# A change to a kernel

A Trainium2 kernel in Tile for eight cores. Each change is traced through the code before it is run; then its result is given, and at the end why.

## The inputs

From the reference program:

~~~python
D_MODEL = 2048
BATCH = 1
SEQ = 512
DEPTH = 1
CHUNK = 64
SSM_WIDTH = D_MODEL // 2
SSM_GROUP = 16
SSM_GROUPS = SSM_WIDTH // SSM_GROUP
SSM_STATE = 64
SSM_DT_MIN = 0.001
SSM_DT_MAX = 0.1
GDN_HEADS = 8
GDN_DK = 128
GDN_DV = 128
GDN_KDIM = GDN_HEADS * GDN_DK
GDN_VDIM = GDN_HEADS * GDN_DV
GDN_CONV_CH = 2 * GDN_KDIM + GDN_VDIM
CONV_WIDTH = 4
GDN_DT_MIN = 0.001
GDN_DT_MAX = 0.1
GDN_A_MAX = 16.0
FFN_HIDDEN = -(-8 * D_MODEL // (3 * 256)) * 256
IN_SIZES = (SSM_WIDTH, GDN_KDIM, GDN_KDIM, GDN_VDIM, GDN_VDIM, GDN_HEADS, GDN_HEADS, D_MODEL, D_MODEL)
PROJ_IN = sum(IN_SIZES)
DEEPNORM_ALPHA = (2 * DEPTH) ** 0.25
DEEPNORM_BETA = (8 * DEPTH) ** -0.25
LN_EPS = 1e-5
NORM_EPS = 1e-6
kernel_name = 'hybrid_s5_gdn_deepnorm_adaln'
_first_inputs = setup_float32
_narrow_inputs = setup_float32
~~~

The reference program's inputs, by name, type and shape, before any split over the cores:

~~~text
x: bfloat16 [1, 512, 2048]
c: bfloat16 [1, 2048]
w_ada: bfloat16 [1, 2048, 12288]
b_ada: bfloat16 [1, 12288]
w_in: bfloat16 [1, 2048, 9232]
ssm_lam_re: bfloat16 [1, 64, 64]
ssm_lam_im: bfloat16 [1, 64, 64]
ssm_log_dt: bfloat16 [1, 64]
ssm_b_re: bfloat16 [1, 64, 64, 16]
ssm_b_im: bfloat16 [1, 64, 64, 16]
ssm_c_re: bfloat16 [1, 64, 16, 64]
ssm_c_im: bfloat16 [1, 64, 16, 64]
ssm_d: bfloat16 [1, 1024]
ssm_w_glu: bfloat16 [1, 1024, 1024]
ssm_b_glu: bfloat16 [1, 1024]
gdn_conv_w: bfloat16 [1, 4, 3072]
gdn_a_log: bfloat16 [1, 8]
gdn_dt_bias: bfloat16 [1, 8]
gdn_norm_w: bfloat16 [1, 128]
w_up_ssm: bfloat16 [1, 1024, 2048]
w_up_gdn: bfloat16 [1, 1024, 2048]
w_mix_out: bfloat16 [1, 2048, 2048]
ln1_g: bfloat16 [1, 2048]
ln1_b: bfloat16 [1, 2048]
ffn_w_in: bfloat16 [1, 2048, 11264]
ffn_w_out: bfloat16 [1, 5632, 2048]
ln2_g: bfloat16 [1, 2048]
ln2_b: bfloat16 [1, 2048]
~~~

## The kernel

This version passes the check below. Parts that the changes do not touch are left out, as marked.

~~~python
import numpy as np
import ml_dtypes
import concourse.bass as bass
from concourse import mybir
from concourse.kernels.custom_comms.mesh import tile_mesh_einops_device
BF = mybir.dt.bfloat16
I32 = mybir.dt.int32
F32 = mybir.dt.float32
AF = mybir.ActivationFunctionType
OP = mybir.AluOpType
RG = [list(range(8))]
ALPHA = 2.0 ** 0.25
LN_EPS = 1e-5
def input_shard_spec():
    s8 = ("core_a", "core_b", "hbm")
    return {
        "ssm_lam_re": (None, s8, None), "ssm_lam_im": (None, s8, None), "ssm_log_dt": (None, s8),
        "ssm_b_re": (None, s8, None, None), "ssm_b_im": (None, s8, None, None),
        "ssm_c_re": (None, s8, None, None), "ssm_c_im": (None, s8, None, None),
        "ssm_d": (None, s8), "ssm_w_glu": (None, None, s8), "ssm_b_glu": (None, s8),
        "gdn_a_log": (None, s8), "gdn_dt_bias": (None, s8),
        "w_up_ssm": (None, None, s8), "w_up_gdn": (None, None, s8), "w_mix_out": (None, s8, None),
        "ffn_w_out": (None, s8, None),
    }
def _constants():
    i = np.arange(128)
    ident = np.eye(128)
    negm = np.where(i[None, :] >= i[:, None], 0.0, -1e30)
    levels = []
# ... lines 30 to 36 left out
    for r in range(8):
        for t in range(16):
            for a in range(2):
                for h in range(2):
                    sel[r * 16 + t, a, h, h * 32 + a * 16 + t] = 1.0
    cb = np.concatenate([ident, negm, swap, bd, sel.reshape(128, 256)] + levels, axis=1)
    U = (i[:, None] <= i[None, :]).astype(np.float32)
    gm = ((i[:, None] // 16) == np.arange(8)[None, :]).astype(np.float32)
# ... lines 45 to 54 left out
    mult = np.tile(np.concatenate([np.arange(64), np.arange(9)])[None, :], (128, 1))
    cf = np.concatenate([U, gm, sg1, -sg1, pair, dif, mult], axis=1).astype(np.float32)
    return cb.astype(ml_dtypes.bfloat16), cf
def kernel(tc, ins, outs):
    nc = tc.nc
    pid = nc.partition_id()
    V, A, G, T = nc.vector, nc.scalar, nc.gpsimd, nc.tensor
    out = outs[0]
    x_in = ins["x"][0]
    cb_np, cf_np = _constants()
    cb_d = nc.inline_tensor(cb_np, name="const_bf")
    cf_d = nc.inline_tensor(cf_np, name="const_f32")
    def act(o, i, f, bias=0.0, scale=1.0):
        return A.activation(o, i, f, bias=bias, scale=scale)
    def tt(o, a, b, op, eng=None):
        return (eng or V).tensor_tensor(out=o, in0=a, in1=b, op=op)
    def ts(o, a, s1, op0, s2=None, op1=None, eng=None):
        kw = {} if op1 is None else {"op1": op1}
        return (eng or V).tensor_scalar(out=o, in0=a, scalar1=s1, scalar2=s2, op0=op0, **kw)
    def stt(o, a, s, b, op0, op1):
        return V.scalar_tensor_tensor(out=o, in0=a, scalar=s, in1=b, op0=op0, op1=op1)
    def after(inst, first):
        tc.add_manual_dep(inst.ins, first.ins.name,
                          mybir.DependencyInfo(mybir.DependencyClass.Sync, mybir.DependencyReason.DATA), reason="order of loads")
    def follow(inst, first):
        tc.add_manual_dep(inst.ins, first.ins.name,
                          mybir.DependencyInfo(mybir.DependencyClass.NoSync, mybir.DependencyReason.DATA), reason="order of issue")
    with tc.sbuf_pool(name="cst", bufs=1) as cp, tc.sbuf_pool(name="one", bufs=1) as sp, \
            tc.sbuf_pool(name="k16", bufs=1) as p16, tc.sbuf_pool(name="k4", bufs=1) as p4, \
            tc.psum_pool(name="pbig", bufs=2) as pb, tc.psum_pool(name="pfill", bufs=2) as pf, \
            tc.psum_pool(name="psm", bufs=4) as pm:
        def big():
            return pb.tile([128, 512], F32, name="big")
        def fill():
            return pf.tile([128, 512], F32, name="fill")
        def sm(dt=F32):
            return pm.tile([128, 512 if dt == F32 else 1024], dt, name="sm" if dt == F32 else "smb", tag="sm")
        def S16(i, name):
            return p16.tile([128, 8192], BF, name=name, tag=f"s{i}")
        def S8(i, name):
            return p16.tile([128, 4096], BF, name=name, tag=f"s{i}")
        def S4(i, name):
            return p4.tile([128, 2048], BF, name=name, tag=f"q{i}")
        A.preload_act_table_set("natural_log_exp_and_others")
        xs = S4(0, "xs")[0:64, :]
        nc.sync.dma_start(out=xs, in_=x_in[bass.ds(pid * 64, 64), :])
        ada_src = ins["w_ada"][0].rearrange("(p k) (j x) -> p k j x", p=128, j=6)
        ada = [None] * 3
        def load_ada(q, slot):
            ada[q] = S16(slot, "ada")[:].rearrange("p (k x) -> p k x", k=16)
            return [nc.sync.dma_start(out=ada[q][:, :, j * 256:(j + 1) * 256],
                                      in_=ada_src[:, :, 2 * q + j, bass.ds(pid * 256, 256)]) for j in range(2)]
        c_t = sp.tile([128, 16], BF, name="c_t")
        idt = cp.tile([128, 128], BF, name="idt")
        nc.sync.dma_start(out=idt[:], in_=cb_d[:, 0:128])
        nc.sync.dma_start(out=c_t[:], in_=ins["c"][0].rearrange("(p k) -> p k", k=16))
        load_ada(0, 0)
        cb = cp.tile([128, cb_np.shape[1]], BF, name="cb")
        ident = idt[:]
        negm = cb[:, 128:256]
        swapm = cb[:, 256:384]
# ... lines 116 to 118 left out
        cf = cp.tile([128, cf_np.shape[1]], F32, name="cf")
        U = cf[:, 0:128]
# ... lines 121 to 126 left out
        rows = sp.tile([11, 384], BF, name="rows")
        V.memset(rows[:], 0.0)
        nc.sync.dma_start(out=rows[0:6, 0:256], in_=ins["b_ada"][0].rearrange("(j x) -> j x", j=6)[:, bass.ds(pid * 256, 256)])
        nc.sync.dma_start(out=rows[6:7, 0:128], in_=ins["gdn_norm_w"][0:1, :])
        nc.sync.dma_start(out=rows[6:7, 128:256], in_=ins["ssm_b_glu"][0:1, :])
        nc.sync.dma_start(out=rows[6:7, 256:384], in_=ins["ssm_d"][0:1, :])
        nc.sync.dma_start(out=rows[7:11, :].rearrange("k (s c) -> k s c", s=3),
                          in_=ins["gdn_conv_w"][0].rearrange("k (s x) -> k s x", s=3)[:, :, bass.ds(pid * 128, 128)])
        nc.sync.dma_start(out=cf[:], in_=cf_d[:, :])
        nc.sync.dma_start(out=cb[:], in_=cb_d[:, :])
        W = ins["w_in"][0].rearrange("(k p) c -> p k c", p=128)
        wqu = S16(4, "wqkvu")
        wqkv = wqu[:, 0:6144].rearrange("p (s k c) -> p s k c", s=3, k=16)
        wu = wqu[:, 6144:8192].rearrange("p (k c) -> p k c", k=16)
        alog = sp.tile([128, 2], BF, name="alog")
        ldt = sp.tile([128, 8], BF, name="ldt")
        lam8 = sp.tile([8, 2, 128], BF, name="lam8")
        b1 = sp.tile([128, 8, 16], BF, name="b1")
        cc1 = sp.tile([128, 128], BF, name="cc1")
        G.dma_start(out=ldt[:], in_=ins["ssm_log_dt"][0:1, :].to_broadcast([128, 8]))
        for s, nm in enumerate(("ssm_lam_re", "ssm_lam_im")):
            G.dma_start(out=lam8[:, s, 0:64], in_=ins[nm][0])
        G.dma_start(out=b1[0:64], in_=ins["ssm_b_re"][0].rearrange("g p h -> p g h"))
        G.dma_start(out=b1[64:128], in_=ins["ssm_b_im"][0].rearrange("g p h -> p g h"))
        G.dma_start(out=cc1[:, 0:64], in_=ins["ssm_c_re"][0].rearrange("g o p -> (g o) p"))
        G.dma_start(out=cc1[:, 64:128], in_=ins["ssm_c_im"][0].rearrange("g o p -> (g o) p"))
        G.dma_start(out=alog[:, 0:1], in_=ins["gdn_a_log"][0:1, :].to_broadcast([128, 1]))
        G.dma_start(out=alog[:, 1:2], in_=ins["gdn_dt_bias"][0:1, :].to_broadcast([128, 1]))
        epst = cp.tile([128, 5], F32, name="epst")
        V.memset(epst[:, 0:1], LN_EPS)
        V.memset(epst[:, 1:2], 1e-6)
        V.memset(epst[:, 2:3], 1.28e-10)
        V.memset(epst[:, 3:4], float(np.pi / 2))
        V.memset(epst[:, 4:5], LN_EPS / (ALPHA * ALPHA))
        onesb = cp.tile([128, 1], BF, name="onesb")
        V.memset(onesb[:], 1.0)
        c128 = cp.tile([128, 128], BF, name="c128")
        V.memset(c128[:], 1.0 / 128)
        c13 = cp.tile([128, 128], BF, name="c13")
        V.memset(c13[:], 2.0 ** -13)
        onesf = cp.tile([128, 128], F32, name="onesf")
        V.memset(onesf[:], 1.0)
        st = sp.tile([64, 4, 6], F32, name="st")
        for k in range(4):
            V.bn_stats(out=st[:, k, :], in_=xs[:, k * 512:(k + 1) * 512])
        mv = sp.tile([64, 2], F32, name="mv")
        V.bn_aggr(out=mv[:], in_=st[:].rearrange("p a b -> p (a b)"))
        rs1 = sp.tile([64, 1], F32, name="rs1")
        act(rs1[:], mv[:, 1:2], AF.Ln, bias=epst[0:64, 0:1])
        act(rs1[:], rs1[:], AF.Exp, scale=-0.5)
        xh = S4(1, "xh")[0:64, :]
        ts(xh, xs, mv[:, 0:1], OP.subtract, rs1[:], OP.mult)
        psx = sm(BF)
        for k in range(16):
            T.transpose(psx[:, k * 64:(k + 1) * 64], xh[:, k * 128:(k + 1) * 128], ident[0:64, 0:64])
        xT = sp.tile([128, 16, 64], BF, name="xT")
        first = V.tensor_copy(xT[:].rearrange("p a b -> p (a b)"), psx[:])
        xg = S16(3, "xg")[:].rearrange("p (r k t) -> p r k t", r=8, k=16)
        tile_mesh_einops_device(tc, xg, xT[:], repeat="R p k f -> S p R k f", replica_groups=RG)
        cs_f = sp.tile([128, 16], F32, name="cs_f")
        ts(cs_f[:], c_t[:], -1.0, OP.mult, 80.0, OP.min)
        act(cs_f[:], cs_f[:], AF.Exp)
        ts(cs_f[:], cs_f[:], 1.0, OP.add)
        V.reciprocal(cs_f[:], cs_f[:])
        cs = sp.tile([128, 16], BF, name="cs")
        tt(cs[:], cs_f[:], c_t[:], OP.mult)
        psr = sm(BF)
        for b in range(3):
            T.transpose(psr[:, b * 12:b * 12 + 11], rows[:, b * 128:(b + 1) * 128], ident[0:11, 0:11])
        cols = sp.tile([128, 3, 11], F32, name="cols")
        V.tensor_copy(cols[:], psr[:, 0:36].rearrange("p (b j) -> p b j", b=3)[:, :, 0:11])
        mods = sp.tile([128, 6, 2], F32, name="mods")
        def mod_part(q):
            pmod = fill()
            for j in range(2):
                for b in range(2):
                    o = j * 2 + b
                    for k in range(16):
                        T.matmul(pmod[:, o:o + 1], lhsT=ada[q][:, k, j * 256 + b * 128:j * 256 + (b + 1) * 128],
                                 rhs=cs[:, k:k + 1], start=(k == 0), stop=(k == 15))
            tt(mods[:, 2 * q:2 * q + 2, :], pmod[:, 0:4].rearrange("p (j b) -> p j b", j=2),
               cols[:, 0:2, 2 * q:2 * q + 2].rearrange("p b j -> p j b"), OP.add)
        mod_part(0)
        modg = sp.tile([128, 8, 4], F32, name="modg")
        tile_mesh_einops_device(tc, modg[:], mods[:, 0:2, :].rearrange("p j b -> p (j b)"),
                                repeat="R p f -> S p R f", replica_groups=RG)
        sc1 = sp.tile([128, 8, 2], F32, name="sc1")
        ts(sc1[:], modg[:, :, 2:4], 1.0, OP.add)
        h = S16(6, "h")[:].rearrange("p (k t) -> p k t", k=16)
        for k in range(16):
            r, b = k // 2, k % 2
            o = h[:, k, :].rearrange("p (r t) -> p r t", r=8)
            if k % 3 == 2:
                act(o, xg[:, :, k, :], AF.Identity, bias=modg[:, r, b:b + 1], scale=sc1[:, r, b:b + 1])
            else:
                h_last = ts(o, xg[:, :, k, :], sc1[:, r, b:b + 1], OP.mult, modg[:, r, b:b + 1], OP.add)
        prev = [first, first]
        def load(o, i, window=False):
            d = nc.sync.dma_start(out=o, in_=i)
            after(d, prev[-2] if window else first)
            if window:
                prev.append(d)
        wba16 = sp.tile([128, 16, 16], BF, name="wba16")
        load(wqkv[:, 1], W[:, :, bass.ds(pid * 128 + 2048, 128)])
        load(wba16[:], W[:, :, 5120:5136])
        load(wqkv[:, 0], W[:, :, bass.ds(pid * 128 + 1024, 128)])
        load(wqkv[:, 2], W[:, :, bass.ds(pid * 128 + 3072, 128)])
        with tc.sbuf_pool(name="k2", bufs=1) as p2, tc.sbuf_pool(name="k1", bufs=1) as p1:
            cnt = [0]
            def K2(name, dt=BF, tag=None):
                return p2.tile([128, 1024 if dt == BF else 512], dt, name=name, tag=tag or name)
            def K1(name, tag=None, bufs=1):
                return p1.tile([128, 512], BF, name=name, tag=tag or name, bufs=bufs)
            V.tensor_copy(lam8[:, :, 64:128], lam8[:, :, 0:64])
            pb2 = sm()
            T.matmul(pb2[:, 0:128], lhsT=swapm, rhs=b1[:].rearrange("p g h -> p (g h)"), start=True, stop=True)
            b2 = sp.tile([128, 8, 16], BF, name="b2")
            V.tensor_copy(b2[:].rearrange("p g h -> p (g h)"), pb2[:, 0:128])
            plam = sm(BF)
            for s in range(2):
                T.transpose(plam[:, s * 8:(s + 1) * 8], lam8[:, s, :], ident[0:8, 0:8])
            lam = sp.tile([128, 2, 8], F32, name="lam")
            V.tensor_copy(lam[:].rearrange("p a b -> p (a b)"), plam[:, 0:16])
            lr, li = lam[:, 0, :], lam[:, 1, :]
            def t8(nm, n=8):
                return sp.tile([128, n], F32, name=nm)
            dt = t8("dt")
            act(dt[:], ldt[:], AF.Exp)
            lrd, th, mag8 = t8("lrd"), t8("th"), t8("mag8")
            tt(lrd[:], lr, dt[:], OP.mult)
            tt(th[:], li, dt[:], OP.mult)
            kk = t8("kk")
            MAGIC = 12582912.0
            ts(kk[:], th[:], float(1 / (2 * np.pi)), OP.mult, MAGIC, OP.add)
# ... lines 261 to 286 left out
            def reduce(t, k):
                ts(k, t, float(1 / (2 * np.pi)), OP.mult, MAGIC, OP.add)
                ts(k, k, -MAGIC, OP.add)
                stt(t, k, -6.28125, t, OP.mult, OP.add)
                stt(t, k, -0.0019353071795864769, t, OP.mult, OP.add)
                ts(t, t, 3.1415925, OP.min, -3.1415925, OP.max)
# ... lines 293 to 301 left out
            ml = sp.tile([128, 8, 9], F32, name="ml")
# ... lines 303 to 311 left out
            ER, EI = sp.tile([128, 8, 64], F32, name="ER"), sp.tile([128, 8, 64], F32, name="EI")
# ... lines 313 to 315 left out
            PR = sp.tile([128, 8, 9], F32, name="PR")
            PI = sp.tile([128, 8, 9], F32, name="PI")
# ... lines 318 to 330 left out
            GR = sp.tile([128, 8, 8], F32, name="GR")
            GI = sp.tile([128, 8, 8], F32, name="GI")
# ... lines 333 to 342 left out
            pC = sm()
            T.matmul(pC[:, 0:128], lhsT=cc1[:], rhs=ident, start=True, stop=True)
            T.matmul(pC[:, 128:256], lhsT=cc1[:], rhs=swapm, start=True, stop=True)
            Cs = sp.tile([128, 2, 128], BF, name="Cs")
            ts(Cs[:].rearrange("p a b -> p (a b)"), pC[:, 0:256], sg1, OP.mult)
            Kbd = K2("Kbd")[:].rearrange("p (t m) -> p t m", t=8)
            for q in range(2):
# ... lines 350 to 353 left out
                tt(Kbd[:, 4 * q:4 * q + 4, :], pK[:].rearrange("p (t m) -> p t m", t=4),
                   bdm.unsqueeze(1).to_broadcast([128, 4, 128]), OP.mult)
            stt(Kbd[:, 0, :], ident, cols[:, 2, 6:7], Kbd[:, 0, :], OP.mult, OP.add)
            pW = sm(BF)
            for t in range(8):
                T.transpose(pW[:, t * 128:(t + 1) * 128], ext[:, t].rearrange("p g h -> p (g h)"), ident)
            WB = K2("WB")[:].rearrange("p (t m) -> p t m", t=8)
            A.copy(WB.rearrange("p a b -> p (a b)"), pW[:])
            WBm = S16(1, "WBm")[:].rearrange("p (g t m) -> p g t m", g=8, t=8)
            for g in range(8):
                if g % 2:
                    act(WBm[:, g], WB, AF.Copy, scale=gmask[:, g:g + 1])
                else:
                    ts(WBm[:, g], WB, gmask[:, g:g + 1], OP.mult)
            CAz = S16(2, "CAz")[:].rearrange("p (g t m) -> p g t m", g=8, t=8)
            G.memset(CAz, 0.0)
            pb_ = lambda t: t[:, :, 1:9].unsqueeze(3).to_broadcast([128, 8, 8, 16])
# ... lines 371 to 377 left out
            G.memset(m8t[:, :, 0:1], 0.0)
            load(wu, W[:, :, bass.ds(pid * 128, 128)])
            for i in load_ada(1, 3):
                after(i, first)
            wz = S4(0, "wz")[:].rearrange("p (k c) -> p k c", k=16)
            load(wz, W[:, :, bass.ds(pid * 128 + 4096, 128)])
            wum = S16(7, "wupmix")
            wup = wum[:, 0:4096].rearrange("p (s k c) -> p s k c", s=2, k=8)
            wmix = wum[:, 4096:8192].rearrange("p (k c) -> p k c", k=2)
            load(wup[:, 0], ins["w_up_ssm"][0].rearrange("(k p) c -> p k c", p=128))
            load(wup[:, 1], ins["w_up_gdn"][0].rearrange("(k p) c -> p k c", p=128))
            load(wmix, ins["w_mix_out"][0].rearrange("(k p) c -> p k c", p=128))
            wglu = sp.tile([128, 8, 128], BF, name="wglu")
            load(wglu[:], ins["ssm_w_glu"][0].rearrange("(k p) c -> p k c", p=128))
            wg = []
            for s in range(2):
                wg.append(S8(f"5{s}", "wg")[:].rearrange("p (k x) -> p k x", k=16))
                load(wg[s], W[:, :, bass.ds(pid * 256 + 5136 + 2048 * s, 256)])
            wba = sp.tile([128, 16, 2], BF, name="wba")
            V.tensor_copy(wba[:], wba16[:].rearrange("p k (s c) -> p k s c", s=2)[:, :, :, bass.ds(pid, 1)].rearrange("p k s c -> p k (s c)"))
            def proj(lhs, ps=big):
                p = ps()
                for k in range(16):
                    T.matmul(p[:], lhsT=lhs(k), rhs=h[:, k, :], start=(k == 0), stop=(k == 15))
                return p
            gd = S16(0, "gdn")
            dg = gd[:, 0:1536].rearrange("p (a b) -> p a b", a=12)
            pad = gd[:, 1536:1536 + 1548].rearrange("p (a b) -> p a b", a=3)
            MLT = gd[:, 3088:3088 + 3584].rearrange("p (l c d) -> p l c d", l=7, c=4)
            Z = gd[:, 6672:6672 + 1024].rearrange("p (c d) -> p c d", c=4)
            for s in range(3):
                for k in range(4):
                    col = cols[:, s, 7 + k:8 + k]
                    ts(dg[:, s * 4 + k, :], ident, col, OP.mult)
            V.memset(pad[:, :, 0:4], 0.0)
            qkvs = [K1("qs"), K1("ks"), K1("vs")]
            def conv(s):
                p = proj(lambda k: wqkv[:, s, k, :])
                A.copy(pad[:, s, 4:516], p[:])
                pc = big()
                for k in range(4):
                    T.matmul(pc[:], lhsT=dg[:, s * 4 + k, :], rhs=pad[:, s, k + 1:k + 513], start=(k == 0), stop=(k == 3))
                return act(qkvs[s][:], pc[:], AF.Silu)
# ... lines 421 to 426 left out
            ba = sp.tile([128, 4, 2], F32, name="ba")
# ... lines 428 to 434 left out
            for i in load_ada(2, 4):
                after(i, first)
            upin = S16(3, "upin")[:].rearrange("p (s r f) -> p s r f", s=2, r=8)
            ygg, ysg = upin[:, 1], upin[:, 0]
            uv = uT[:].rearrange("p (c j) -> p c j", j=8)
# ... lines 440 to 460 left out
            X = K1("X", "b")[:].rearrange("p (g c) -> p g c", g=8)
            tt(X.rearrange("p a b -> p (a b)"), x1_[:], x2_[:], OP.add)
            pYs = big()
            yv = pYs[:].rearrange("p (c i) -> p c i", i=8)
            T.matmul(pYs[:], lhsT=Kbd[:, 0, :], rhs=uT[:], start=True, stop=False)
            for t in range(1, 8):
                T.matmul(yv[:, :, t:8], lhsT=Kbd[:, t, :], rhs=uv[:, :, 0:8 - t], start=False, stop=False)
            for g in range(8):
                for i in range(8):
                    T.matmul(yv[:, 1:64, i], lhsT=CAz[:, g, i, :], rhs=X[:, g, 0:63], start=False, stop=(g == 7 and i == 7))
            zt = K1("zt", "c")
            act(zt[:], pYs[:], AF.Gelu_apprx_tanh)
            zg = S16(1, "zg")[:, 0:4096][:].rearrange("p (r f) -> p r f", r=8)
            tile_mesh_einops_device(tc, zg, zt[:], repeat="R p f -> S p R f", replica_groups=RG)
            pgl = big()
            for r in range(8):
                T.matmul(pgl[:], lhsT=wglu[:, r, :], rhs=zg[:, r, :], start=(r == 0), stop=(r == 7))
            hbg = sp.tile([128, 1], F32, name="hbg")
# ... lines 479 to 482 left out
            stt(ys[:], sgl[:], 1.0, zt[:], OP.add, OP.mult)
            tile_mesh_einops_device(tc, ysg, ys[:], repeat="R p f -> S p R f", replica_groups=RG)
            qs, ks, vs = qkvs[0][:], qkvs[1][:], qkvs[2][:]
            def t4(nm):
                return sp.tile([128, 4], F32, name=nm)
# ... lines 488 to 495 left out
            alf = sp.tile([128, 2], F32, name="alf")
            with tc.issue_after(h_last.ins):
                V.tensor_copy(alf[:], alog[:])
            xa, xb, gt = t4("xa"), t4("xb"), t4("gt")
# ... lines 500 to 504 left out
            nea = sp.tile([128, 1], F32, name="nea")
# ... lines 506 to 528 left out
            bcb = sp.tile([128, 4], BF, name="bcb")
            V.tensor_copy(bcb[:], bcol[:])
            eGb = sp.tile([128, 4], BF, name="eGb")
            V.tensor_copy(eGb[:], eG[:])
            prA = sm()
            for c in range(4):
                o = prA[:, c * 128:(c + 1) * 128]
                T.matmul(o, lhsT=gt[:, c:c + 1].to_broadcast([128, 128]), rhs=U, start=True, stop=False)
                T.matmul(o, lhsT=ident, rhs=negm, start=False, stop=True)
            dta = K1("dta")
            for c in range(4):
                act(dta[:, c * 128:(c + 1) * 128], prA[:, c * 128:(c + 1) * 128], AF.Exp, bias=cj[:, c:c + 1])
            pB = sm()
            for c in range(4):
                T.matmul(pB[:, c * 128:(c + 1) * 128], lhsT=bcb[:, c:c + 1].to_broadcast([128, 128]), rhs=ident, start=True, stop=True)
            kbT = K1("kbT")
            tt(kbT[:], ks, pB[:], OP.mult)
            pE = sm()
            for c in range(4):
                T.matmul(pE[:, c * 128:(c + 1) * 128], lhsT=eGb[:, c:c + 1].to_broadcast([128, 128]), rhs=ident, start=True, stop=True)
            qd = K1("qd")
            tt(qd[:], qs, pE[:], OP.mult)
# ... lines 551 to 554 left out
            MT = K1("MT")[:].rearrange("p (c d) -> p c d", c=4)
            tt(MT.rearrange("p a b -> p (a b)"), pKK[:], dta[:], OP.mult)
            TTm = [[None, None], [None, None]]
            def evac(g, o, p, add=None):
                if g:
                    A.copy(o, p)
                elif add is None:
                    V.tensor_copy(o, p)
                else:
                    tt(o, p, add, OP.add)
            for l in range(7):
                tt(MLT[:, l], MT, lvl[l].unsqueeze(1).to_broadcast([128, 4, 128]), OP.mult)
                if l == 0:
                    for g in range(2):
                        cur = K1("TTm", bufs=4)[:].rearrange("p (s c d) -> p s c d", s=2, c=2)
                        tt(cur[:, 0], MLT[:, 0, 2 * g:2 * g + 2], ident.unsqueeze(1).to_broadcast([128, 2, 128]), OP.add)
                        p0 = sm()
                        for c in range(2):
                            T.matmul(p0[:, c * 128:(c + 1) * 128], lhsT=cur[:, 0, c], rhs=ident, start=True, stop=True)
                        evac(g, cur[:, 1], p0[:, 0:256].rearrange("p (c d) -> p c d", c=2))
                        TTm[g] = cur
            for l in range(1, 7):
# ... lines 577 to 583 left out
                for g in range(2):
# ... lines 585 to 587 left out
                    for s_ in range(n):
                        for c in range(2):
                            o = pT[:, s_ * 256 + c * 128:s_ * 256 + (c + 1) * 128]
                            y = Ys[g][:, c * 128:(c + 1) * 128]
                            if g:
                                T.matmul(o, lhsT=ident, rhs=old[:, s_, c], start=True, stop=False)
                            if s_ == 0:
                                T.matmul(o, lhsT=y, rhs=old[:, 0, c], start=(g == 0), stop=True)
# ... lines 596 to 607 left out
            for c in range(4):
                s_ = slice(c * 128, (c + 1) * 128)
                T.transpose(pkt[:, s_], ks[:, s_], ident)
                T.transpose(pvt[:, s_], vs[:, s_], ident)
            kt = K1("kt", "sqk")[:].rearrange("p (c d) -> p c d", c=4)
            r4 = lambda p: p[:, 0:512].rearrange("p (c d) -> p c d", c=4)
# ... lines 614 to 630 left out
            for c in (1, 2):
                stt(AcT[:, c, :], ident, gtot[:, c:c + 1], pA[:, c * 128:(c + 1) * 128], OP.mult, OP.subtract)
            pQ = sm()
            for c in (1, 2, 3):
# ... lines 635 to 637 left out
            S = [None]
            pO = sm()
            for c in range(4):
                s_ = slice(c * 128, (c + 1) * 128)
                T.matmul(pO[:, s_], lhsT=u_(c), rhs=attT[:, s_], start=True, stop=(c == 0))
                if c > 0:
                    T.matmul(pO[:, s_], lhsT=S[c][:], rhs=Qt[:, s_], start=False, stop=True)
                if c < 3:
                    pS = sm()
                    T.matmul(pS[:, 0:128], lhsT=kt[:, c, :], rhs=u_(c), start=True, stop=(c == 0))
                    if c > 0:
                        T.matmul(pS[:, 0:128], lhsT=AcT[:, c, :], rhs=S[c][:], start=False, stop=True)
                    Sn = sp.tile([128, 128], BF, name=f"S{c}")
                    V.tensor_copy(Sn[:], pS[:, 0:128])
# ... lines 652 to 654 left out
            act(zs[:], pz[:], AF.Silu)
            ts(zs[:], zs[:], cols[:, 0, 6:7], OP.mult, 2.0, OP.mult)
            sqo = K1("sqo", "dta")
            act(sqo[:], pO[:], AF.Square)
            yo = K2("yo", F32)
            tt(yo[:], pO[:], zs[:], OP.mult)
            pN = sm()
            T.matmul(pN[:], lhsT=c128[:], rhs=sqo[:], start=True, stop=False)
            T.matmul(pN[:], lhsT=c13[:], rhs=sqq[:], start=False, stop=True)
            rso = K2("rso", F32, tag="uw")
            act(rso[:], pN[:], AF.Ln, bias=epst[:, 2:3])
            act(rso[:], rso[:], AF.Exp, scale=-0.5)
            yg = K1("yg", "qs")
            tt(yg[:], yo[:], rso[:], OP.mult)
            tile_mesh_einops_device(tc, ygg, yg[:], repeat="R p f -> S p R f", replica_groups=RG)
        gts = S4(4, "gts")[:].rearrange("p (x a b) -> p x a b", x=2, a=4)
        def gates(X):
            for s in range(2):
                for m in range(2):
                    p = fill()
                    for k in range(16):
                        T.matmul(p[:, 0:256], lhsT=wg[s][:, k, m * 128:(m + 1) * 128], rhs=h[:, k, X * 256:(X + 1) * 256],
                                 start=(k == 0), stop=(k == 15))
                    o = gts[:, X, s * 2 + m, :]
                    act(o, p[:, 0:256], AF.Tanh, scale=0.5)
        gates(0)
        mod_part(2)
        modf = sp.tile([128, 8, 8], F32, name="modf")
        tile_mesh_einops_device(tc, modf[:], mods[:, 2:6, :].rearrange("p j b -> p (j b)"),
                                repeat="R p f -> S p R f", replica_groups=RG)
        gmrow, gfrow = S4(2, "gmrow"), S4(3, "gfrow")
        gvb = sp.tile([128, 2, 16], BF, name="gvb")
        for s, (j, row) in enumerate(((0, gmrow), (3, gfrow))):
            ts(gvb[:, s, :].rearrange("p (r b) -> p r b", r=8), modf[:, :, 2 * j:2 * j + 2], (0.25, 1.0)[s] / ALPHA, OP.mult)
            for q in range(4):
                p = fill()
                for k in range(4):
                    T.matmul(p[:, k * 128:(k + 1) * 128], lhsT=gvb[:, s, 4 * q + k:4 * q + k + 1].to_broadcast([128, 128]), rhs=ident,
                             start=True, stop=True)
                A.copy(row[:, q * 512:(q + 1) * 512], p[:])
        for k in range(2):
            for n in range(4):
                s_ = slice(n * 512, (n + 1) * 512)
                tt(wmix[:, k, s_], wmix[:, k, s_], gmrow[:, s_], OP.mult, G)
        shf = sp.tile([128, 16], F32, name="shf")
        scf = sp.tile([128, 16], F32, name="scf")
        V.tensor_copy(shf[:].rearrange("p (r b) -> p r b", r=8), modf[:, :, 2:4])
        ts(scf[:].rearrange("p (r b) -> p r b", r=8), modf[:, :, 4:6], 1.0, OP.add)
        F = ins["ffn_w_in"][0].rearrange("(k p) c -> p k c", p=128)
        wf = [None] * 3
        wf[1] = S16(1, "wf")[:].rearrange("p (k c) -> p k c", k=16)
        wf[2] = S16(2, "wf")[:].rearrange("p (k c) -> p k c", k=16)
        wf[0] = S16(4, "wf")[:].rearrange("p (k c) -> p k c", k=16)
        for k in range(0, 16, 4):
            load(wf[1][:, k:k + 4], F[:, k:k + 4, bass.ds(pid * 704 + 5632, 512)], window=True)
        load(wf[2][:, :, 0:128], F[:, :, bass.ds(pid * 704 + 512, 128)], window=True)
        load(wf[2][:, :, 128:256], F[:, :, bass.ds(pid * 704 + 5632 + 512, 128)], window=True)
        load(wf[2][:, :, 256:320], F[:, :, bass.ds(pid * 704 + 640, 64)], window=True)
        load(wf[2][:, :, 320:384], F[:, :, bass.ds(pid * 704 + 5632 + 640, 64)], window=True)
        for k in range(0, 16, 4):
            load(wf[0][:, k:k + 4], F[:, k:k + 4, bass.ds(pid * 704, 512)], window=True)
        woa = S16(0, "woa")[:].rearrange("p (k c) -> p k c", k=4)
        for k in range(4):
            load(woa[:, k], ins["ffn_w_out"][0, k * 128:(k + 1) * 128, :], window=True)
        with tc.sbuf_pool(name="late", bufs=1, reuse_waits="tile") as lp:
            def LT(name, p, n, dt=BF, tag=None, bufs=1):
                return lp.tile([p, n], dt, name=name, tag=tag or name, bufs=bufs)
            xres = S4(1, "xres")[0:64, :].rearrange("p (x c) -> p x c", x=2)
            xsrc = x_in.rearrange("(x a p t) (h c) -> x h a p t c", x=2, a=2, p=8, h=2)
            for X in range(2):
                for hh in range(2):
                    for a in range(2):
                        load(xres[hh * 32 + a * 16:hh * 32 + (a + 1) * 16, X, :],
                             xsrc[X, hh, a, bass.ds(pid, 1)].rearrange("p t c -> (p t) c"))
            ln1 = LT("ln1", 64, 2048)[:].rearrange("p (a b) -> p a b", a=2)
            ln2 = S4(0, "ln2")[0:64, :].rearrange("p (a b) -> p a b", a=2)
            for lt, nms in ((ln1, ("ln1_g", "ln1_b")), (ln2, ("ln2_g", "ln2_b"))):
                for s, nm in enumerate(nms):
                    for hh in range(2):
                        load(lt[hh * 32:(hh + 1) * 32, s, :],
                             ins[nm][0:1, hh * 1024:(hh + 1) * 1024].to_broadcast([32, 1024]))
            def merge(X):
                s_ = slice(X * 256, (X + 1) * 256)
                mg = LT("mg", 128, 512, bufs=2)[:].rearrange("p (b f) -> p b f", b=2)
                for m in range(2):
                    pus = big()
                    for r in range(8):
                        T.matmul(pus[:, 0:256], lhsT=wup[:, 0, r, m * 128:(m + 1) * 128], rhs=ysg[:, r, s_], start=(r == 0), stop=(r == 7))
                    m1 = LT("m1", 128, 256, F32, bufs=2)
                    stt(m1[:], gts[:, X, m, :], 1.0, pus[:, 0:256], OP.add, OP.mult)
                    pug = fill()
                    for r in range(8):
                        T.matmul(pug[:, 0:256], lhsT=wup[:, 1, r, m * 128:(m + 1) * 128], rhs=ygg[:, r, s_], start=(r == 0), stop=(r == 7))
                    m2 = LT("m2", 128, 256, F32, bufs=2)
                    stt(m2[:], gts[:, X, 2 + m, :], 1.0, pug[:, 0:256], OP.add, OP.mult)
                    tt(mg[:, m, :], m1[:], m2[:], OP.add)
                return mg
            def exchange(lhs, rhs, kps, grow):
                part = LT("part", 128, 2048, bufs=2)
                land = LT("land", 128, 2048, bufs=2)
                for n in range(4):
                    p = (big, fill)[n % 2]()
                    for k, kp in enumerate(kps):
                        T.matmul(p[:], lhsT=lhs(k, kp), rhs=rhs(k, kp, slice(n * 512, (n + 1) * 512)),
                                 start=(k == 0), stop=(k == len(kps) - 1))
                    if grow is None:
                        A.copy(part[:, n * 512:(n + 1) * 512], p[:])
                    else:
                        tt(part[:, n * 512:(n + 1) * 512], p[:], grow[:, n * 512:(n + 1) * 512], OP.mult)
                tile_mesh_einops_device(tc, land[:], part[:], rearrange="R (S t) c -> S (R t) c", replica_groups=RG)
                return land
            def summed(lands, resid):
                ps = [sm(), sm()]
                for q in range(2):
                    T.matmul(ps[q][0:64, :], lhsT=ident[0:64, 0:64], rhs=resid[:, q * 512:(q + 1) * 512], start=True, stop=False)
                for a in range(2):
                    for q in range(2):
                        for hh in range(2):
                            T.matmul(ps[q][0:64, :], lhsT=selm[:, a, hh, :],
                                     rhs=lands[a][:, hh * 1024 + q * 512:hh * 1024 + (q + 1) * 512],
                                     start=False, stop=(a == 1 and hh == 1))
                return [p[0:64, :] for p in ps]
            def stats(srcs, eps):
                fst = LT("fst", 64, 12, F32, bufs=2)
                for q in range(2):
                    V.bn_stats(out=fst[:, q * 6:(q + 1) * 6], in_=srcs[q])
                fmv = LT("fmv", 64, 2, F32, bufs=2)
                V.bn_aggr(out=fmv[:], in_=fst[:])
                pp = sm()
                T.matmul(pp[0:64, 0:2], lhsT=pairm, rhs=fmv[:], start=True, stop=True)
                T.matmul(pp[0:64, 2:3], lhsT=difm, rhs=fmv[:, 0:1], start=True, stop=True)
                fm = LT("fm", 64, 8, F32, bufs=2)
                mu, y, w, x, xn = (fm[:, i:i + 1] for i in range(5))
                V.tensor_copy(fm[:, 5:8], pp[0:64, 0:3])
                stt(x, fm[:, 7:8], fm[:, 7:8], fm[:, 6:7], OP.mult, OP.add)
                ts(x, x, eps, OP.add)
                ts(w.bitcast(I32), x.bitcast(I32), 1, OP.logical_shift_right)
                ts(xn, x, -0.5, OP.mult)
                ts(y.bitcast(I32), w.bitcast(I32), -1.0, OP.mult, float(0x5f3759df), OP.add)
                for _ in range(3):
                    stt(w, y, xn, y, OP.mult, OP.mult)
                    stt(y, w, 1.5, y, OP.add, OP.mult)
                return fm[:, 5:6], y
            def norm_gain(srcs, o, st_, ln):
                mu, r = st_
                for q in range(2):
                    s_ = slice(q * 512, (q + 1) * 512)
                    xn = LT("xn", 64, 512, F32, bufs=2)
                    stt(xn[:], srcs[q], mu, ln[:, 0, s_], OP.subtract, OP.mult)
                    stt(o[:, s_], xn[:], r, ln[:, 1, s_], OP.mult, OP.add)
            x1 = [None, None]
            def mixer_out(X, mg):
                lands = [exchange(lambda k, kp: mg[:, k, a * 128:(a + 1) * 128], lambda k, kp, n: wmix[:, k, n], (128, 128), None)
                         for a in range(2)]
                ps = summed(lands, xres[:, X, :])
                x1[X] = LT("x1", 64, 1024, bufs=2)
                norm_gain(ps, x1[X], stats(ps, LN_EPS / (ALPHA * ALPHA)), ln1)
                mu, r = stats([x1[X][:, 0:512], x1[X][:, 512:1024]], LN_EPS)
                xh2 = LT("xh2", 64, 1024)
                ts(xh2[:], x1[X][:], mu, OP.subtract, r, OP.mult)
                pt = sm(BF)
                for k in range(8):
                    T.transpose(pt[:, k * 64:(k + 1) * 64], xh2[:, k * 128:(k + 1) * 128], ident[0:64, 0:64])
                pv = pt[:, 0:512].rearrange("p (k h t) -> p h k t", k=8, h=2)
                hs = LT("hs", 128, 512, bufs=2)
                hv = hs[:].rearrange("p (h k t) -> p h k t", h=2, k=8)
                for kc in range(16):
                    o, i = hv[:, kc // 8, kc % 8], pv[:, kc // 8, kc % 8]
                    if kc % 3 == 2:
# ... lines 824 to 826 left out
                h2g = S8(f"5{X}", "h2g")[:].rearrange("p (r f) -> p r f", r=8)
                tile_mesh_einops_device(tc, h2g, hs[:], repeat="R p f -> S p R f", replica_groups=RG)
                return h2g.rearrange("p r (k t) -> p k r t", k=16)
            mgA = merge(0)
# ... lines 831 to 833 left out
            h2B = mixer_out(1, mgB)
            wobh = S16(6, "wobh")
            wob = wobh[:, 0:4096].rearrange("p (k c) -> p k c", k=2)
            load(wob[:, 0, :], ins["ffn_w_out"][0, 512:640, :], window=True)
            load(wob[0:64, 1, :], ins["ffn_w_out"][0, 640:704, :], window=True)
            G.memset(wob[64:128, 1, :], 0.0)
            G.memset(wobh[64:128, 4096:4096 + 3072].rearrange("p (x k f) -> p x k f", x=2, k=6)[:, :, 5, :], 0.0)
            wo = [woa[:, k] for k in range(4)] + [wob[:, k] for k in range(2)]
            for X, h2 in ((0, h2A), (1, h2B)):
                hid = wobh[:, 4096 + X * 1536:4096 + (X + 1) * 1536].rearrange("p (k f) -> p k f", k=6)
                def ffn_in(wt, c0, ps=big):
                    p = ps()
                    for k in range(16):
                        T.matmul(p[:, 0:256], lhsT=wt[:, k, c0:c0 + 128], rhs=h2[:, k], start=(k == 0), stop=(k == 15))
                    return p
                rat = lambda t: t.rearrange("p (r a t) -> p r a t", r=8, a=2)
                art = lambda t: t.rearrange("p (a r t) -> p r a t", r=8, a=2)
                for m in range(5):
                    pg = ffn_in(wf[0], m * 128) if m < 4 else ffn_in(wf[2], 0)
                    sg = LT("m1", 128, 256, F32, bufs=2)
                    act(sg[:], pg[:, 0:256], AF.Silu)
                    pu2 = ffn_in(wf[1], m * 128, ps=fill) if m < 4 else ffn_in(wf[2], 128, ps=fill)
                    tt(art(hid[:, m, :]), rat(sg[:]), rat(pu2[:, 0:256]), OP.mult)
                pl = ffn_in(wf[2], 256)
                sg = LT("m1", 128, 256, F32, bufs=2)
                act(sg[0:64], pl[0:64, 0:256], AF.Silu)
                tt(art(hid[0:64, 5, :]), rat(sg[0:64]), rat(pl[64:128, 0:256]), OP.mult)
                lands = [exchange(lambda k, kp: hid[0:kp, k, a * 128:(a + 1) * 128], lambda k, kp, n: wo[k][0:kp, n], (128,) * 6, gfrow)
                         for a in range(2)]
                ps = summed(lands, x1[X])
                fob = LT("xh2", 64, 1024)
                norm_gain(ps, fob, stats(ps, LN_EPS / (ALPHA * ALPHA)), ln2)
                fin = S16((7, 1)[X], "fin")[0:64, :].rearrange("p (r c) -> p r c", r=8)
                tile_mesh_einops_device(tc, fin, fob[:], repeat="R p f -> S p R f", replica_groups=RG)
                od = out[0].rearrange("(x a r t) (h c) -> x h a t r c", x=2, a=2, r=8, h=2)
                for hh in range(2):
                    for a in range(2):
                        (nc.sync if hh else nc.scalar).dma_start(out=od[X, hh, a], in_=fin[hh * 32 + a * 16:hh * 32 + (a + 1) * 16, :, :])
~~~

## The check

Each version is built for the chip and then run in the instruction-level simulator with its race detector on. The run must end, and the outputs must be finite and agree with the reference within bounds. A version can fail by a data race, a semaphore race, a deadlock, NaN or inf, wrong values, a read of memory that it has not written, or a refusal by the build. The simulator fills memory that was never written with NaN and refuses most reads of bytes that still belong to an earlier tile. Tile gives a tile its slot at its first write; tiles of one tag take their slots in the order in which the code first writes them, while other ready work may be reordered; a deadlock over slots is found when the kernel is built. The race detector takes semaphore waits and drains, with what follows from them, as order. Queue order serves between TensorE's matmuls and transposes, except in the row-tile case below; on another engine it does not order a compute instruction's write after an earlier compute instruction's read, whatever the distance. It also counts as data races, when nothing orders them, two engines on one PSUM bank and 32-partition quadrant, reads included; two matmuls from different row tiles of one tiling mode into one bank and quadrant; and two Pool instructions in which different Q7 cores both read or both write the same 16 partitions, the cores being counted from each operand's start partition. A wait on an engine's compute instruction covers its earlier compute instructions. Most reads of SBUF or PSUM bytes last written under another tensor's name are refused, padding included.

## Change 1, to the kernel above

~~~diff
--- before.py
+++ after.py
@@ -179,10 +179,9 @@
         psx = sm(BF)
         for k in range(16):
             T.transpose(psx[:, k * 64:(k + 1) * 64], xh[:, k * 128:(k + 1) * 128], ident[0:64, 0:64])
-        xT = sp.tile([128, 16, 64], BF, name="xT")
-        first = V.tensor_copy(xT[:].rearrange("p a b -> p (a b)"), psx[:])
-        xg = S16(3, "xg")[:].rearrange("p (r k t) -> p r k t", r=8, k=16)
-        tile_mesh_einops_device(tc, xg, xT[:], repeat="R p k f -> S p R k f", replica_groups=RG)
+        xT = sp.tile([128, 1032], BF, name="xT")
+        V.tensor_copy(xT[:, 0:1024], psx[:])
+        xmod = xT[:, 1024:1032].bitcast(F32)
         cs_f = sp.tile([128, 16], F32, name="cs_f")
         ts(cs_f[:], c_t[:], -1.0, OP.mult, 80.0, OP.min)
         act(cs_f[:], cs_f[:], AF.Exp)
@@ -207,9 +206,11 @@
             tt(mods[:, 2 * q:2 * q + 2, :], pmod[:, 0:4].rearrange("p (j b) -> p j b", j=2),
                cols[:, 0:2, 2 * q:2 * q + 2].rearrange("p b j -> p j b"), OP.add)
         mod_part(0)
-        modg = sp.tile([128, 8, 4], F32, name="modg")
-        tile_mesh_einops_device(tc, modg[:], mods[:, 0:2, :].rearrange("p j b -> p (j b)"),
-                                repeat="R p f -> S p R f", replica_groups=RG)
+        first = V.tensor_copy(xmod, mods[:, 0:2, :].rearrange("p j b -> p (j b)"))
+        xga = p16.tile([128, 8256], BF, name="xg", tag="s3")[:].rearrange("p (r f) -> p r f", r=8)
+        tile_mesh_einops_device(tc, xga, xT[:], repeat="R p f -> S p R f", replica_groups=RG)
+        xg = xga[:, :, 0:1024].rearrange("p r (k t) -> p r k t", k=16)
+        modg = xga[:, :, 1024:1032].bitcast(F32)
         sc1 = sp.tile([128, 8, 2], F32, name="sc1")
         ts(sc1[:], modg[:, :, 2:4], 1.0, OP.add)
         h = S16(6, "h")[:].rearrange("p (k t) -> p k t", k=16)
@@ -700,22 +701,6 @@
         scf = sp.tile([128, 16], F32, name="scf")
         V.tensor_copy(shf[:].rearrange("p (r b) -> p r b", r=8), modf[:, :, 2:4])
         ts(scf[:].rearrange("p (r b) -> p r b", r=8), modf[:, :, 4:6], 1.0, OP.add)
-        F = ins["ffn_w_in"][0].rearrange("(k p) c -> p k c", p=128)
-        wf = [None] * 3
-        wf[1] = S16(1, "wf")[:].rearrange("p (k c) -> p k c", k=16)
-        wf[2] = S16(2, "wf")[:].rearrange("p (k c) -> p k c", k=16)
-        wf[0] = S16(4, "wf")[:].rearrange("p (k c) -> p k c", k=16)
-        for k in range(0, 16, 4):
-            load(wf[1][:, k:k + 4], F[:, k:k + 4, bass.ds(pid * 704 + 5632, 512)], window=True)
-        load(wf[2][:, :, 0:128], F[:, :, bass.ds(pid * 704 + 512, 128)], window=True)
-        load(wf[2][:, :, 128:256], F[:, :, bass.ds(pid * 704 + 5632 + 512, 128)], window=True)
-        load(wf[2][:, :, 256:320], F[:, :, bass.ds(pid * 704 + 640, 64)], window=True)
-        load(wf[2][:, :, 320:384], F[:, :, bass.ds(pid * 704 + 5632 + 640, 64)], window=True)
-        for k in range(0, 16, 4):
-            load(wf[0][:, k:k + 4], F[:, k:k + 4, bass.ds(pid * 704, 512)], window=True)
-        woa = S16(0, "woa")[:].rearrange("p (k c) -> p k c", k=4)
-        for k in range(4):
-            load(woa[:, k], ins["ffn_w_out"][0, k * 128:(k + 1) * 128, :], window=True)
         with tc.sbuf_pool(name="late", bufs=1, reuse_waits="tile") as lp:
             def LT(name, p, n, dt=BF, tag=None, bufs=1):
                 return lp.tile([p, n], dt, name=name, tag=tag or name, bufs=bufs)
@@ -733,6 +718,22 @@
                     for hh in range(2):
                         load(lt[hh * 32:(hh + 1) * 32, s, :],
                              ins[nm][0:1, hh * 1024:(hh + 1) * 1024].to_broadcast([32, 1024]))
+            F = ins["ffn_w_in"][0].rearrange("(k p) c -> p k c", p=128)
+            wf = [None] * 3
+            wf[1] = S16(1, "wf")[:].rearrange("p (k c) -> p k c", k=16)
+            wf[2] = S16(2, "wf")[:].rearrange("p (k c) -> p k c", k=16)
+            wf[0] = S16(4, "wf")[:].rearrange("p (k c) -> p k c", k=16)
+            for k in range(0, 16, 4):
+                load(wf[1][:, k:k + 4], F[:, k:k + 4, bass.ds(pid * 704 + 5632, 512)], window=True)
+            load(wf[2][:, :, 0:128], F[:, :, bass.ds(pid * 704 + 512, 128)], window=True)
+            load(wf[2][:, :, 128:256], F[:, :, bass.ds(pid * 704 + 5632 + 512, 128)], window=True)
+            load(wf[2][:, :, 256:320], F[:, :, bass.ds(pid * 704 + 640, 64)], window=True)
+            load(wf[2][:, :, 320:384], F[:, :, bass.ds(pid * 704 + 5632 + 640, 64)], window=True)
+            for k in range(0, 16, 4):
+                load(wf[0][:, k:k + 4], F[:, k:k + 4, bass.ds(pid * 704, 512)], window=True)
+            woa = S16(0, "woa")[:].rearrange("p (k c) -> p k c", k=4)
+            for k in range(4):
+                load(woa[:, k], ins["ffn_w_out"][0, k * 128:(k + 1) * 128, :], window=True)
             def merge(X):
                 s_ = slice(X * 256, (X + 1) * 256)
                 mg = LT("mg", 128, 512, bufs=2)[:].rearrange("p (b f) -> p b f", b=2)
@@ -765,14 +766,14 @@
                 return land
             def summed(lands, resid):
                 ps = [sm(), sm()]
-                for q in range(2):
-                    T.matmul(ps[q][0:64, :], lhsT=ident[0:64, 0:64], rhs=resid[:, q * 512:(q + 1) * 512], start=True, stop=False)
                 for a in range(2):
                     for q in range(2):
                         for hh in range(2):
                             T.matmul(ps[q][0:64, :], lhsT=selm[:, a, hh, :],
                                      rhs=lands[a][:, hh * 1024 + q * 512:hh * 1024 + (q + 1) * 512],
-                                     start=False, stop=(a == 1 and hh == 1))
+                                     start=(a == 0 and hh == 0), stop=False)
+                for q in range(2):
+                    T.matmul(ps[q][0:64, :], lhsT=ident[0:64, 0:64], rhs=resid[:, q * 512:(q + 1) * 512], start=False, stop=True)
                 return [p[0:64, :] for p in ps]
             def stats(srcs, eps):
                 fst = LT("fst", 64, 12, F32, bufs=2)
~~~

### Trace

1. The hunks, in order.
 - Hunk 1: `xT` becomes `[128, 1032]` BF. Columns 0:1024 take `psx`, `xmod` is columns 1024:1032 viewed as F32, and the first `xg` collective is removed.
 - Hunk 2: the `modg` tile and its collective are removed. `first` becomes the copy of `mods` into `xmod`; one collective fills `xga` (tag `s3`, 8256 BF); `xg` and `modg` become views.
 - Hunks 3 and 4: the `wf` and `woa` tiles and loads move into the `late` scope, behind the `xres`, `ln1` and `ln2` loads.
 - Hunk 5: in `summed`, the `resid` matmuls move from first to last, with `start`/`stop` rewritten (two `sm` banks).

2. Shapes and bytes of `xT`. The first copy writes bytes 0 to 2047 of each partition: 16 transposes × 64 = 1024 columns, matching `psx`'s 1024. `xmod` covers bytes 2048 to 2063, which is 8 BF or 4 F32. Its source `mods[:, 0:2, :]` flattens to 2 × 2 = 4 F32. The collective reads all 1032 columns, and both writers precede it under the tensor name `xT`. No column is left unwritten.

3. Does the receiving layout agree with its readers? `xga` is `[128, 8, 1032]`, and 8 × 1032 = 8256. For r=0 the activations are BF 0 to 1023 and the modulation bytes 2048 to 2063. For r=4 the block starts at byte 8256 and its F32 part at 10304; for r=7, at 14448 and 16496, ending at 16512. All F32 starts divide by 4, and the row step of 1032 BF is 516 F32, a whole number. `xg` is p, 8, 16, 64 as before. `modg` is `[128, 8, 4]`, so `modg[:, :, 2:4]` fits `sc1`, and `modg[:, r, b:b+1]` remains an F32 `[128,1]` scalar beside F32 `sc1`. The Trainium skill (VectorE perf modes) asks that two pointer scalars share a dtype; they do. The order j then b is unchanged: shift at 0:2, scale at 2:4.

4. Can carrying F32 bits as BF damage them or raise a NaN? A low half of an F32 may have the bit pattern of a bf16 NaN. The collective is a `repeat` form with equal dtypes and no reduction. The Trainium skill's DMA page describes a cast only where source and destination dtypes differ, and the default operation as a copy of bytes. Arithmetic reads the bytes only through the F32 view. The helper's body is not printed; on the printed lines the values arrive whole.

5. Does the later `first` close a cycle? It needs `mods`, from `mod_part(0)`, which reads `ada[0]`, `cs` and `cols`.
 - `ada[0]` is loaded by `load_ada(0, 0)` with no `after`.
 - `cs` comes from `c_t` and `cols` from `rows`, both plain `nc.sync.dma_start` issued earlier; `ident` is `idt`, also early.
 - Every `load(...)` is traced after `first`, and none feeds `mod_part(0)`.
 So the chain is early loads, `mod_part(0)`, `first`, then `load`. `prev = [first, first]` stands after the new definition, so the name is bound. It is acyclic.

6. Slot `s3`. First writes are `xg`, then `load_ada(1, 3)`, then `upin`. The ada load must wait until the readers of `xga` finish: the `sc1` operation and the sixteen `h` operations, through `xg` and `modg`. Formerly `modg` had its own storage, so could a later reader meet overwritten bytes? Its printed readers are `sc1` and the `h` loop only, all before `load_ada(1, 3)`. The release depends on all accessors, bias operands included. None of those readers depends on the ada load. The tile grows by 128 bytes, `xT` by 16, and `modg` returned 128; growth is small, so no space total is formed.

7. Ordering removed with the collectives. The old `xg` collective waited on the `xT` copy and the old `modg` one on `mods`; the single one waits on both writes to `xT`. The new copy follows the `tt` into `mods` on the same engine with a tracked dependency, for which Tile emits the wait. `h` needs only `xga`, through `xg`, `modg` and `sc1`. No wait disappears without its consumer being covered.

8. The moved loads. The `window` chain: the first `wf[1]` load takes `prev[-2]` = `first`, the second also `first`, the third the first load, and so on; only printed order relative to non-window loads alters. Could a load ahead of `wf` wait on something that needs `wf`? `xres` needs tag `q1`, last held by `xh`, read by the first transposes. `ln2` needs `q0`, last printed as `wz`, read by the gated branch before. `ln1` needs `late` space that earlier held `k1`/`k2` tiles, whose readers end with the `yg` exchange. None reads `wf` or `woa`.
 `wf[1]`, `wf[2]`, `wf[0]` and `woa` use tags s1, s2, s4 and s0 after `zg`, `CAz`, `ada[2]` and `gd`, in the same per-tag order as before; `fin` on s1 still comes later. `F`, `wf` and `woa` are bound before the FFN uses them. No read is moved ahead of its write.

9. `summed` by hand. With a=0, q=0: hh=0 has `start=True` on `ps[0][0:64, :]`, and hh=1 adds. With q=1 the same happens in `ps[1]`. With a=1 all four add. Then `ident` × `resid` adds to each with `stop=True`. Each bank gets one start and one stop, covering 64 partitions × 512 columns. The Trainium skill (PSUM) says `first_mm` clears the whole bank over the quadrants written; two tiles own two banks, so neither clears the other's partials. The sum is the same six... in fact four `selm` products plus one residual per bank.

10. Is the K=64 after K=128 order a row-tile race? `selm` uses all 128 rows and `ident[0:64, 0:64]` uses rows 0 to 63: tiles of different sizes, so not two row tiles of one tiling mode, and both sit at row and column 0. The skill says MATMULs start and complete in program order. The readers in `stats` and `norm_gain` depend on the last write of each tile, now the residual one. `resid` is written before: `xres` by loads, `x1[X]` by `norm_gain`.

11. `sm` slots. `ps[0]` and `ps[1]` are first written in code order 0, 1, then `pp`, then `pt`. The first writer is now a land matmul, and lands use `big` and `fill`, not `sm`. Four buffers hold two `ps` plus `pp` with one spare; no new holder waits on itself. The body of `mixer_out` is partly left out, which does not bear on this.

12. Weighing. No certain fault emerges. The riskiest new access is the F32 view of BF bytes inside `xga`, closed by the offsets 2064·r + 2048 and by the write of `xmod` before the collective. The residual doubt lies in bitcast dependency tracking or the unprinted helper's treatment of NaN-like halves. The later `first` would be next, closed by the early plain loads. The forecast is a pass.

Verdict before the run: it passes the check (chance of passing: 77 in 100).

### Result

The version produced NaN or inf.

~~~text
concourse.bass_interp.WorkerFailure: Worker process crashed during simulation: 5 (exit code 1), 7 (exit code 1), 8 (exit code 1)
Worker 5 raised bass_rust.NonfiniteError: xT_201 has 1 nan elements, 0.0007570251937984497%
(The other workers' errors are in this exception's `raised`, and on stderr.)
~~~

## Trying a fix

The message names `xT_201`: 1 NaN, 0.000757% of 128 × 1032 = 132096 elements, so the whole tile was counted as BF. Columns 0:1024 hold finite normalised values. Columns 1024:1032 hold four F32 modulations per partition, written through `xmod`; the collective passes `xT[:]` as BF, which makes each low mantissa half an element of its own. One such half has all exponent bits set and a nonzero fraction. Step 4 raised this and dismissed it because no arithmetic reads the halves. The line `xT = sp.tile([128, 1032], BF, name="xT")` set it off; `xga` repeats the slip. The payload needs a type in which every element is finite. F32 supplies it without rounding: a pair of finite BF values has a finite high half, hence a finite F32 exponent. Both tiles change.

~~~diff
--- before.py
+++ after.py
@@ -180,7 +180,7 @@
         for k in range(16):
             T.transpose(psx[:, k * 64:(k + 1) * 64], xh[:, k * 128:(k + 1) * 128], ident[0:64, 0:64])
-        xT = sp.tile([128, 1032], BF, name="xT")
-        V.tensor_copy(xT[:, 0:1024], psx[:])
-        xmod = xT[:, 1024:1032].bitcast(F32)
+        xT = sp.tile([128, 516], F32, name="xT")
+        V.tensor_copy(xT[:, 0:512].bitcast(BF), psx[:])
+        xmod = xT[:, 512:516]
         cs_f = sp.tile([128, 16], F32, name="cs_f")
         ts(cs_f[:], c_t[:], -1.0, OP.mult, 80.0, OP.min)
@@ -208,8 +208,8 @@
         mod_part(0)
         first = V.tensor_copy(xmod, mods[:, 0:2, :].rearrange("p j b -> p (j b)"))
-        xga = p16.tile([128, 8256], BF, name="xg", tag="s3")[:].rearrange("p (r f) -> p r f", r=8)
+        xga = p16.tile([128, 4128], F32, name="xg", tag="s3")[:].rearrange("p (r f) -> p r f", r=8)
         tile_mesh_einops_device(tc, xga, xT[:], repeat="R p f -> S p R f", replica_groups=RG)
-        xg = xga[:, :, 0:1024].rearrange("p r (k t) -> p r k t", k=16)
-        modg = xga[:, :, 1024:1032].bitcast(F32)
+        xg = xga[:, :, 0:512].bitcast(BF).rearrange("p r (k t) -> p r k t", k=16)
+        modg = xga[:, :, 512:516]
         sc1 = sp.tile([128, 8, 2], F32, name="sc1")
         ts(sc1[:], modg[:, :, 2:4], 1.0, OP.add)
~~~

The collective now reads 516 F32 per partition, each either a real modulation or a pair of finite BF values, so none is NaN or inf. Byte offsets stay 2064·r and 2064·r + 2048, and both tiles keep their sizes, 2064 and 16512 bytes. The new risk is `bitcast` from F32 to BF on a sliced, three-dimensional view. Beyond it, the moved loads or the reordered `summed` could hide a later fault, though neither shows one on the printed lines. Chance of passing: 83 in 100.

The patched version passed the check.

The run confirms that with F32 carriers no NaN stops the simulator, and that `bitcast` from F32 to BF on the sliced views, the moved loads and the reordered `summed` pass together; none was tested alone, and the patched version was not run on a chip. The patch only quiets the check: the same bytes move to the same offsets, with no added order. It gives up no part of the change.

## Why change 1 failed

The checker also judges the elements that this collective moves, and it judged these as BF. The message names no instruction, but one NaN counted over all 132096 elements fits the collective, which reads the whole tile as BF. The check lists NaN or inf as a failure by itself.

The low half of an F32 is arbitrary mantissa bits. If its bits 7 to 14 are all ones and bits 0 to 6 are not all zero, it is a BF NaN. One core has 128 × 4 = 512 low halves; with bits spread evenly, each is such a pattern at 127/128 × 1/256, so about two would be expected per core.

Before the change, the modulations travelled as F32 in their own collective, from `mods` to `modg`, and `xT` held only BF values, so each transfer read its data in the dtype in which they had been written.

On a chip this transfer is a plain copy between equal dtypes, so only the checker objects.

The trace in hindsight. Step 4 went wrong. It raised exactly this question, "A low half of an F32 may have the bit pattern of a bf16 NaN", and closed it with "Arithmetic reads the bytes only through the F32 view". That answers whether a value is damaged, which was sound. It assumed without checking that the finiteness test looks only at arithmetic. Counting 512 low halves per core on eight cores, at about one in 258, would have shown some sixteen NaN patterns expected overall: near certainty rather than residual doubt. Step 12 kept the NaN-like halves only as a residual doubt about the helper and forecast a pass.

Step 8 counts the window chain rightly: `prev` starts with two copies of `first`, so the first two loads follow `first` and the third follows the first load. Step 9's "the same six... in fact four" ends on the right number, four.

To carry over. When a change packs F32 words into a BF tile, check the dtype in which each transfer reads them: a low half can be a BF NaN pattern, and this simulator stops on it even where only bytes are moved.
